# A change to a kernel

A Trainium2 kernel in raw Bass. Each change is traced through the code before it is run; then its result is given, and at the end why.

## The inputs

From the reference program:

~~~python
D_MODEL = 1024
BATCH = 1
SEQ = 256
DEPTH = 2
N_META = 16
D_MIX = D_MODEL
POOL_WIDTH = D_MIX // 4
POOL_WINDOWS = (2, 4, 8, 16)
POOL_GROUP = POOL_WIDTH // len(POOL_WINDOWS)
CONV_WIDTH = D_MIX // 4
CONV_K = 3
GLA_WIDTH = D_MIX // 2
GLA_HEADS = 4
GLA_DV = GLA_WIDTH // GLA_HEADS
GLA_DK = GLA_DV // 2
GLA_KW = GLA_HEADS * GLA_DK
GLA_GATE_RANK = 16
GLA_TAU = 16.0
GLA_CHUNK = 64
D_FF = 2816
FFN_RESID = 0.5
EPS = 1e-6
PROJ_SIZES = (POOL_WIDTH, CONV_WIDTH, CONV_WIDTH, CONV_WIDTH, GLA_KW, GLA_KW, GLA_WIDTH, GLA_GATE_RANK, GLA_WIDTH)
D_PROJ = sum(PROJ_SIZES)
kernel_name = 'hymba_pool_conv_gla_macaron_block'
_drawn_inputs = setup_inputs
def setup_inputs(seed: int = 0) -> dict:
    key = jax.random.key(seed)
    ks = jax.random.split(key, 22)
    f32 = jnp.float32
    nrm = lambda k, shape, s: jax.random.normal(k, shape, f32) * s
    gain = lambda k, shape: 1.0 + 0.02 * jax.random.normal(k, shape, f32)
    return {
        'x': nrm(ks[0], (BATCH, SEQ, D_MODEL), 1.0),
        'meta': nrm(ks[1], (N_META, D_MODEL), 1.0),
        'ffn1_pre': gain(ks[2], (DEPTH, D_MODEL)),
        'ffn1_post': gain(ks[3], (DEPTH, D_MODEL)),
        'ffn1_wg': nrm(ks[4], (DEPTH, D_MODEL, D_FF), D_MODEL ** -0.5),
        'ffn1_wu': nrm(ks[5], (DEPTH, D_MODEL, D_FF), D_MODEL ** -0.5),
        'ffn1_wd': nrm(ks[6], (DEPTH, D_FF, D_MODEL), D_FF ** -0.5),
        'mix_pre': gain(ks[7], (DEPTH, D_MODEL)),
        'mix_post': gain(ks[8], (DEPTH, D_MODEL)),
        'w_in': nrm(ks[9], (DEPTH, D_MODEL, D_PROJ), D_MODEL ** -0.5),
        'pool_w': nrm(ks[10], (DEPTH, len(POOL_WINDOWS), POOL_GROUP, POOL_GROUP), POOL_GROUP ** -0.5),
        'pool_scale': gain(ks[11], (DEPTH, POOL_WIDTH)),
        'conv_w': nrm(ks[12], (DEPTH, CONV_K, CONV_WIDTH), CONV_K ** -0.5),
        'gla_w2': nrm(ks[13], (DEPTH, GLA_GATE_RANK, GLA_KW), GLA_GATE_RANK ** -0.5),
        'gla_b2': nrm(ks[14], (DEPTH, GLA_KW), 0.01),
        'gla_norm': gain(ks[15], (DEPTH, GLA_WIDTH)),
        'w_out': nrm(ks[16], (DEPTH, D_MIX, D_MODEL), D_MIX ** -0.5),
        'ffn2_pre': gain(ks[17], (DEPTH, D_MODEL)),
        'ffn2_post': gain(ks[18], (DEPTH, D_MODEL)),
        'ffn2_wg': nrm(ks[19], (DEPTH, D_MODEL, D_FF), D_MODEL ** -0.5),
        'ffn2_wu': nrm(ks[20], (DEPTH, D_MODEL, D_FF), D_MODEL ** -0.5),
        'ffn2_wd': nrm(ks[21], (DEPTH, D_FF, D_MODEL), D_FF ** -0.5),
    }
def setup_inputs(seed=0):
    import zlib
    import numpy as np
    out = dict(_drawn_inputs(seed))
    spreads = {}
    factors = {'ffn1_post': 3.232,
     'mix_post': 2.691,
     'pool_scale': 12.181,
     'gla_b2': 8.0,
     'gla_norm': 13.593,
     'ffn2_pre': 4.072,
     'ffn2_post': 16.417}
    for name, (base, spread) in spreads.items():
        noise = np.random.default_rng([zlib.crc32(name.encode()), seed]).standard_normal(out[name].shape)
        drawn = base * np.exp(spread * noise) if base else spread * noise
        out[name] = __import__('jax').numpy.asarray(drawn.astype(out[name].dtype))
    for name, factor in factors.items():
        out[name] = (out[name] * factor).astype(out[name].dtype)
    return out
~~~

## The kernel

This version passes the check below. Parts that the changes do not touch are left out, as marked.

~~~python
from contextlib import ExitStack
import numpy as np
import concourse.bass as bass
from concourse import mybir
ALU = mybir.AluOpType
ACT = mybir.ActivationFunctionType
F32 = mybir.dt.float32
F32R = mybir.dt.float32r
I32 = mybir.dt.int32
U32 = mybir.dt.uint32
P = 128
NMETA = 16
D = 1024
KT = D // P
# ... lines 15 to 19 left out
RING = 4
UNIT = 2048
DOWN_K = (6, 6, 5, 5)
LAST_K = (4, 4, 4, 4, 4, 2)
# ... lines 24 to 30 stand in the diff
OUT = {name: n + 1 for n, name in enumerate(("q", "k", "pool", "cb", "cc", "cu", "g0", "g1"))}
EVACS = len(OUT)
POOL_WINDOWS = (2, 4, 8, 16)
# ... lines 34 to 38 left out
def shape_constants(T):
# ... lines 40 to 42 left out
    for g, w in enumerate(POOL_WINDOWS):
        at = P + (g // 2) * T
        c[(g % 2) * 64:(g % 2) * 64 + 64, at:at + T] = 1.0 / np.minimum(t + 1, w)
    s, t = np.arange(P)[:, None] % 32, np.arange(32)[None, :]
    at = P + 2 * T
# ... lines 48 to 52 left out
def trunk(nc, x, meta, ffn1_pre, ffn1_post, ffn1_wg, ffn1_wu, ffn1_wd, mix_pre, mix_post, w_in,
# ... lines 54 to 56 left out
    T = SEQ + NMETA
    DEPTH = w_in.shape[0]
    TAIL = T - 2 * P
    FFN_UNITS = 2 * GROUPS + 4 * len(DOWN_K)
    phases = []
    u0 = 0
    for layer in range(DEPTH):
        for kind in ("ffn1", "mix", "ffn2"):
            last = layer == DEPTH - 1
            phases.append(dict(
                kind=kind, layer=layer, u0=u0, b=len(phases),
                f=2 * layer + (kind == "ffn2"),
                m=layer,
                t_in=NMETA if last and kind == "ffn2" else 0,
                t_out=NMETA if last and kind != "ffn1" else 0))
            u0 += MIX_UNITS if kind == "mix" else FFN_UNITS
    NB = len(phases)
    def weights(ph):
        wg, wu, wd = (ffn1_wg, ffn1_wu, ffn1_wd) if ph["kind"] == "ffn1" else (ffn2_wg, ffn2_wu, ffn2_wd)
        tiled = lambda w: w[ph["layer"]].rearrange("(k p) n -> p k n", p=P)
        return tiled(wg), tiled(wu), tiled(wd)
    ctx = ExitStack()
    with ctx:
        def sb(name, shape, dt=F32):
            return ctx.enter_context(nc.sbuf_tensor(name, shape, dt))
        def sem(name):
            return ctx.enter_context(nc.semaphore(name))
        h = sb("h", [P, KT, T])
        x_hi = sb("x_hi", [P, KT, T], F32R)
        x_lo = sb("x_lo", [P, KT, T], F32R)
# ... lines 87 to 90 left out
        raw = sb("raw", [P, RING, UNIT])
        w_hi = sb("w_hi", [P, RING, UNIT], F32R)
        w_lo = sb("w_lo", [P, RING, UNIT], F32R)
        cst = sb("cst", [P, P + 2 * T + MASKED * 32])
        w_glow = sb("w_glow", [P, DEPTH * KT, NMETA])
# ... lines 96 to 101 stand in the diff
        wp = sb("wp", [P, DEPTH, 2, P])
        ident = cst[:, 0:P]
        inv_count = cst[:, P:P + 2 * T].rearrange("p (a t) -> p a t", a=2)
        r_mem = nc.dram_tensor("r_mem", [2 * DEPTH, 4, T // 4], F32, kind="Internal").ap()
        o_mem = nc.dram_tensor("o_mem", [DEPTH, HEADS, T], F32, kind="Internal").ap()
        sq_odd = sb("sq_odd", [P, 2, T])
        mean4 = sb("mean4", [P, T // 4])
        root4 = sb("root4", [P, T // 4])
# ... lines 110 to 112 left out
        def mask(n, rows, cols):
            at = P + 2 * T + n * 32
# ... lines 115 to 120 left out
        arena_at = nc.sbuf_base - arena_bytes
        laid = [0]
        def place(name, shape, dt=F32):
            n = 4 * int(np.prod(shape[1:]))
            t = nc.alloc_sbuf_tensor_at(name, shape, dt, offset=arena_at + laid[0])
            laid[0] += n
            assert laid[0] <= arena_bytes, (name, laid[0], arena_bytes)
            return t
# ... lines 129 to 135 stand in the diff
        par_rows = sq_odd[:, 0, 0:P]
        laid[0] = 0
        q = place("q", [P, 2, T])
# ... lines 139 to 169 left out
        ps = ctx.enter_context(nc.psum_tensor("ps", [P, 8, 512], F32))
        raw_in = [sem(f"raw_in{i}") for i in range(RING)]
        unit_hi = sem("unit_hi")
        unit_lo = sem("unit_lo")
        unit_used = sem("unit_used")
# ... lines 175 to 192 left out
        h_ready = sem("h_ready")
        xh_ready = sem("xh_ready")
        xl_ready = sem("xl_ready")
# ... lines 196 to 201 left out
        r_pre_in = sem("r_pre_in")
        o_stored = sem("o_stored")
        r_pre_out = sem("r_pre_out")
# ... lines 205 to 210 stand in the diff
        silu_done = sem("silu_done")
        up_evac = sem("up_evac")
        hid_mul = sem("hid_mul")
        hid_hi_ready = sem("hid_hi_ready")
        hid_lo_ready = sem("hid_lo_ready")
        pair_out = sem("pair_out")
# ... lines 217 to 266 left out
        C = {}
# ... lines 268 to 276 left out
        def col(name, layer, i):
            base, per = C[name]
            c = base + layer * per + i
            return par[:, c:c + 1]
        def load_rows(eng, name, src, per, landed):
# ... lines 282 to 286 left out
            eng.dma_start(par_rows[r0:r0 + DEPTH * per, :], by_tile).then_inc(landed, 16)
        def f32(ap):
            return ap.bitcast(F32)
        def quarters(x_, t0):
            return x_[:, t0:T].rearrange("p (j t) -> p j t", j=4)
        def squares(blk, pair):
            if phases[blk]["kind"] == "mix":
                return sq_odd if pair % 2 else dec[:, pair // 2]
            return sq_all[:, 2 * pair:2 * pair + 2]
        def spread(ph_t0, n):
# ... lines 297 to 302 stand in the diff
        def proj_from(ph, name):
            if name in ("q", "cb", "g0", "g1"):
                return ph["t_out"]
            return max(ph["t_out"] - 2, 0) if name in ("cc", "cu") else 0
# ... lines 307 to 309 left out
        def _(sp):
            def load(slot, value, *copies):
                sp.wait_ge(unit_lo, value)
                for dst, src in copies:
                    sp.dma_start(dst, src).then_inc(raw_in[slot], 16)
            def first_unit():
                wg, wu, _ = weights(phases[0])
                dst = raw[:, 0].rearrange("p (s k n) -> p s k n", s=2, k=4)
                sp.dma_start(meta_tok[:, :], meta).then_inc(meta_in, 16)
                for half in range(2):
# ... lines 320 to 322 left out
                    if half:
                        sp.dma_start(dst[:, 0, ks], wg[:, ks, 0:256]).then_inc(raw_in[0], 16)
                    sp.dma_start(dst[:, 1, ks], wu[:, ks, 0:256]).then_inc(raw_in[0] if half else first_up_in, 16)
# ... lines 326 to 340 left out
            for ph in phases:
# ... lines 342 to 384 left out
                else:
                    wi = w_in[layer].rearrange("(k p) n -> p k n", p=P)
                    wo = w_out[layer].rearrange("(k p) n -> p k n", p=P)
                    def block_unit(j, w, k0, nk, c0, n):
                        slot = (u0 + j) % RING
                        dst = raw[:, slot, 0:nk * n].rearrange("p (k n) -> p k n", k=nk)
# ... lines 391 to 405 left out
        def _(act):
# ... lines 407 to 415 left out
            load_table(ACT.Copy)
            def high(slot, n, arrived, free):
                act.wait_ge(raw_in[slot], arrived)
                act.wait_ge(unit_used, free)
                act.activation(w_hi[:, slot, 0:n], raw[:, slot, 0:n], ACT.Copy).then_inc(unit_hi, 1)
# ... lines 421 to 428 stand in the diff
            def pair_evac(blk, pair, bank, t0, sem_, count):
                src = ps[:, bank:bank + 2, 0:T - t0]
                mix = phases[blk]["kind"] == "mix"
                if pair < 3:
                    act.wait_ge(sem_, count)
                    dst = squares(blk, pair)
                    act.activation(dst[:, :, t0:T], src, ACT.Square).then_inc(sq_pair, 1)
                    act.activation(f[:, 2 * pair:2 * pair + 2, t0:T], src, ACT.Copy).then_inc(pair_out, 1)
                else:
                    if mix:
                        act.wait_ge(sq_used, phases[blk]["m"] + 1)
                    dst = squares(blk, 3)
                    act.wait_ge(tile_done, blk + 1)
# ... lines 442 to 447 stand in the diff
            def first_high():
                tiles = lambda w: w[:, 0].rearrange("p (s n) -> p s n", s=2)[:, :, 512:1024]
                act.wait_ge(raw_in[0], 32)
                act.activation(tiles(w_hi), tiles(raw), ACT.Copy).then_inc(unit_hi, 1)
# ... lines 452 to 471 left out
            for ph in phases:
                u0, layer, bnd, t0 = ph["u0"], ph["layer"], ph["b"], ph["t_in"]
                if bnd:
                    split_h(bnd, {"ffn1": "ffn1_pre", "mix": "mix_pre", "ffn2": "ffn2_pre"}[ph["kind"]], layer, t0)
                w4 = (T - t0) // 4
                act.wait_ge(ss_pre, bnd + 1)
                act.activation(mean4[:, 0:w4], ps[:, 4, 0:w4], ACT.Sqrt, bias=eps[:, :],
                               scale=1.0 / D).then_inc(pre_root, 1)
# ... lines 480 to 491 left out
                if ph["kind"] != "mix":
                    fi = ph["f"]
                    def group(parity, ua, i4, i32, idx, dst, first=False):
# ... lines 495 to 497 left out
                        act.wait_ge(gate_ready, idx)
# ... lines 499 to 502 left out
                        act.activation(dst, up[:, parity, :, t0:T], ACT.Copy).then_inc(hid_hi_ready, 1)
# ... lines 504 to 518 left out
                    for pair in range(KT // 2):
# ... lines 520 to 522 left out
                        for j in range(4):
                            u = d0 + 4 * pair + j + RING
                            if not last_pair:
# ... lines 526 to 531 stand in the diff
                    def ahead(j):
                        high_unit(u0 + j, UNIT)
                    def decays(j):
                        act.wait_ge(dec_arg, JOBS * m + j + 1)
                        n = T if j < TAILED or j == JOBS - 1 else 2 * P
                        if j == 0:
                            act.activation(inv_dec[:, :, :], dec[:, 0], ACT.Exp, scale=-1.0 / TAU).then_inc(inv_exp, 1)
# ... lines 539 to 541 left out
                    def scores_out(j):
                        act.wait_ge(job_mm, JOBS * m + j + 1)
                        bank = job_bank(j)
                        if j < JOBS - 2:
                            bs = 2 * BASE << (j - 1)
                            hf = bs // 2
                            for o in range(0, P, bs):
                                src = ps[o:o + hf, bank:bank + 2, 0:4 * hf].rearrange("p r (g t) -> p r g t", g=4)
                                dst = s_all[o:o + hf, :, :, o + hf:o + bs].rearrange("p c (a r) t -> p r (c a) t", r=2)
# ... lines 551 to 555 left out
                        else:
                            for c, at in ((0, 2 * P), (1, P)):
                                src = ps[:, bank:bank + 2, 2 * TAIL * c:2 * TAIL * (c + 1)]
# ... lines 559 to 626 left out
                    for n in range(2):
# ... lines 628 to 630 left out
                        if n == 0:
                            act.wait_ge(o_inv, m + 1)
                            act.dma_start(o_mem[m, :, t1:T], la[0:P:32, 1, t1:T]).then_inc(o_stored, 16)
# ... lines 634 to 637 left out
                    for a in range(4):
                        act.wait_ge(y_ready, 6 * m + a + 3)
                        high_y(x_hi[:, 4 + a, t1:T], y_head[:, a, t1:T])
                    ahead(13)
                    ahead(14)
                    load_table(ACT.Sqrt)
# ... lines 644 to 649 stand in the diff
                t_end = ph["t_out"] if ph["kind"] == "mix" else t0
                act.wait_ge(ss_post, bnd + 1)
                w4 = (T - t_end) // 4
                act.activation(mean4[:, 0:w4], ps[:, 3, 0:w4], ACT.Sqrt, bias=eps[:, :],
                               scale=1.0 / D).then_inc(post_root, 1)
        @block.vector
        def _(v_):
            own = [0]
            def mark(ins):
                ins.then_inc(dve, 1)
                own[0] += 1
                return own[0]
            def low(slot, n, count):
                v_.wait_ge(unit_hi, count)
                v_.tensor_tensor(w_lo[:, slot, 0:n], raw[:, slot, 0:n], f32(w_hi[:, slot, 0:n]), ALU.subtract)\
                  .then_inc(unit_lo, 1)
            def low_unit(u, n):
                low(u % RING, n, u + 1)
# ... lines 668 to 704 stand in the diff
                v_.reciprocal(root4[:, 0:w4], mean4[:, 0:w4]).then_inc(done, 1)
            def last_rows(u0):
                d0 = u0 + UP_UNITS
# ... lines 708 to 716 left out
                v_.wait_ge(unit_used, d0 + len(LAST_K) + RING)
# ... lines 718 to 722 left out
                for tt in range(2):
# ... lines 724 to 728 left out
                    v_.scalar_tensor_tensor(last_ms[:, tt, 0:1], moments[:, tt, 0:1], moments[:, tt, 0:1],
                                            moments[:, tt, 1:2], ALU.mult, ALU.add).then_inc(tok_ms, 1)
# ... lines 731 to 756 left out
            def first_low():
                tiles = lambda w: w[:, 0].rearrange("p (s n) -> p s n", s=2)[:, :, 512:1024]
                v_.wait_ge(unit_hi, 1)
                v_.tensor_tensor(tiles(w_lo), tiles(raw), f32(tiles(w_hi)), ALU.subtract).then_inc(unit_lo, 1)
# ... lines 761 to 766 left out
            v_.tensor_copy(par[:, 0:n_first], ps[:, 2, 0:n_first]).then_inc(par_ready, 1)
            v_.wait_ge(meta_tr, 1)
            v_.tensor_copy(h[:, :, 0:NMETA], ps[:, 3, 0:KT * NMETA].rearrange("p (k t) -> p k t", k=KT)).then_inc(meta_h, 1)
            def low_x(kk):
                v_.wait_ge(xh_ready, kk + 1)
                v_.scalar_tensor_tensor(x_lo[:, kk, :], h[:, kk, :], col("ffn1_pre", 0, kk),
                                        f32(x_hi[:, kk, :]), ALU.mult, ALU.subtract).then_inc(xl_ready, 1)
            def first_h(kk):
                v_.wait_ge(ends_tr, kk + 2)
                v_.tensor_copy(h[:, kk, NMETA:T], ps[:, 4 + kk % 4, 0:2 * P]).then_inc(h_ready, 1)
# ... lines 777 to 783 left out
            for kk in range(4):
                low_x(kk)
            for kk in range(4, KT):
                first_h(kk)
            low_unit(1, UNIT)
            for kk in range(4, KT):
# ... lines 790 to 797 stand in the diff
                if ph["kind"] != "mix":
# ... lines 799 to 811 stand in the diff
                    group(0, u0 + RING, 0, GROUPS * fi + 1, first=True)
                    with v_.Fori(0, GROUPS // 2) as i:
                        for g in (1, 2):
# ... lines 815 to 819 left out
                    for pair in range(KT // 2):
                        last_pair = pair == KT // 2 - 1
                        for j in range(4):
                            u = d0 + 4 * pair + j + RING
                            if not last_pair:
# ... lines 825 to 832 stand in the diff
                                             par[:, c0:c0 + DEPTH * KT].unsqueeze(2).to_broadcast([P, DEPTH * KT, NMETA]),
                                             ALU.mult).then_inc(glow_ready, 1)
                    t_end = t0
                else:
                    m, t_end = ph["m"], ph["t_out"]
                    t1, tz = t_end, proj_from(ph, "cc")
                    def ahead(j):
                        low_unit(u0 + j, UNIT)
# ... lines 841 to 876 left out
                    def k_decay(j):
# ... lines 878 to 882 left out
                        v_.tensor_tensor(keys(kd[:, j % 2]), keys(k), keys(d), ALU.mult).then_inc(k_dec, 1)
                    def take_scores(j):
                        v_.wait_ge(job_mm, JOBS * m + j + 1)
                        bank = job_bank(j)
                        src = ps[:, bank:bank + 2, 0:P].rearrange("p r (g t) -> p r g t", g=4)
# ... lines 888 to 896 left out
                    def low_y(n, kk, src):
                        v_.wait_ge(y_hi, 8 * m + n)
                        hi, lo = (yq_hi, yq_lo) if kk < 4 else (x_hi, x_lo)
                        v_.tensor_tensor(lo[:, kk, t1:T], src, f32(hi[:, kk, t1:T]), ALU.subtract).then_inc(y_lo, 1)
                    def out_of_psum(name, dst, bank, used, by=r_pre):
                        ta = proj_from(ph, name)
                        v_.wait_ge(unit_used, last_of(ph, used))
# ... lines 904 to 906 left out
                    for a in range(2):
                        w4 = T // 4
                        last = v_.tensor_scalar(la[:, a, :].rearrange("p (j t) -> p j t", j=4),
                                                ps[:, 4:8, a * w4:(a + 1) * w4], col("gla_b2", layer, a),
# ... lines 911 to 917 stand in the diff
                    v_.wait_ge(lt_step, 3 * m + 3)
                    flat = lambda x_: x_[:, :, :].rearrange("p a t -> p (a t)")
                    c = mark(v_.scalar_tensor_tensor(flat(la), flat(la), 0.0, flat(lt), ALU.min, ALU.subtract))
# ... lines 921 to 972 left out
                    for a in range(2):
                        v_.wait_ge(dve, c - 1 + a)
                        v_.tensor_tensor(c_cu[:, a, t1:T], c_cu[:, a, t1:T], c_b[:, a, t1:T], ALU.mult).then_inc(y_ready, 1)
# ... lines 976 to 981 left out
                    v_.reciprocal(la[:, 1, t1:T], la[:, 0, t1:T]).then_inc(o_inv, 1)
# ... lines 983 to 993 left out
                    for a in range(4):
                        v_.tensor_tensor(y_head[:, a, t1:T], y_head[:, a, t1:T], o_inverse[:, a, t1:T], ALU.mult)\
                          .then_inc(y_ready, 1)
# ... lines 997 to 1004 stand in the diff
                last.then_inc(pair_out, 1)
                invert(post_root, bnd + 1, post_inv, t_end)
                nx = phases[bnd + 1]
                new_h(bnd + 1, POST[ph["kind"]], PRE[nx["kind"]], layer, nx["layer"], t_end)
        @block.gpsimd
        def _(pool):
# ... lines 1011 to 1013 left out
            def add_squares(blk, pairs, t0):
                acc = squares(blk, 0)
                for pair in range(1, pairs):
                    pool.wait_ge(sq_pair, 5 * blk + pair + 1)
                    ins = pool.tensor_tensor(acc[:, :, t0:T], acc[:, :, t0:T], squares(blk, pair)[:, :, t0:T], ALU.add)
                    ins.then_inc(sq_step, 1)
# ... lines 1020 to 1023 left out
                pool.tensor_tensor(acc[:, 0, t0:T], acc[:, 0, t0:T], acc[:, 1, t0:T], ALU.add).then_inc(sq_acc, 1)
            step_ = [0]
            def add_h_squares(bnd, t0):
# ... lines 1027 to 1032 stand in the diff
                pool.wait_ge(sq_half, 2 * bnd)
                add(0, 2, 8).then_inc(sq_sum, 1)
                add(4, 5, 8).then_inc(sq_sum, 1)
                add(6, 7, 8).then_inc(sq_sum, 1)
            for ph in phases:
# ... lines 1038 to 1040 left out
                if ph["kind"] != "mix":
                    fi = ph["f"]
                    def group(parity, idx, dst_hi, dst_lo):
                        pool.wait_ge(silu_done, idx)
                        pool.wait_ge(up_evac, idx + 2)
                        pool.tensor_tensor(up[:, parity, :, t0:T], gate[:, parity, :, t0:T],
                                           up[:, parity, :, t0:T], ALU.mult).then_inc(hid_mul, 1)
# ... lines 1048 to 1117 left out
        def _(pe):
            def mm3(out_, wh, wl, xh, xl, first, last):
                pe.matmul(out_, wh, xh, start=first, stop=False)
                pe.matmul(out_, wh, xl, start=False, stop=False)
                return pe.matmul(out_, wl, xh, start=False, stop=last)
            def unit(slot, count, view, k_list, m_list, bank, xs, t0, k_first, k_last, high=None, low=None,
# ... lines 1124 to 1133 left out
                for n, ms_ in enumerate(m_sets):
                    for kk, kg in enumerate(k_list):
# ... lines 1136 to 1138 left out
                        if high:
                            pe.wait_ge(*high(kg))
# ... lines 1141 to 1155 left out
                last.then_inc(unit_used, 1)
            def up_view(slot):
                def view(w, kk, mm):
                    tiles = w[:, slot].rearrange("p (s k n) -> p s k n", s=2, k=4)
                    return tiles[:, mm // 2, kk, (mm % 2) * P:(mm % 2 + 1) * P]
                return view
            def k_view(slot, nk, n):
                def view(w, kk, mm):
                    return w[:, slot, 0:nk * n].rearrange("p (k n) -> p k n", k=nk)[:, kk, mm * P:(mm + 1) * P]
                return view
            def add_tile(bank, src, t0, first, last):
                w4 = (T - t0) // 4
                for j in range(4):
# ... lines 1169 to 1178 stand in the diff
                pe.wait_ge(sq_acc, blk + 1)
                if phases[blk]["kind"] == "mix":
                    pe.wait_ge(pair_out, 4 * blk + 2)
                add_tile(3, squares(blk, 0)[:, 0], t0, True, False)
                if phases[blk]["kind"] == "mix":
# ... lines 1184 to 1186 left out
            def sum_tile(blk, t0, n):
                pe.wait_ge(sq_pair, 5 * blk + 4 + n)
                last = add_tile(3, squares(blk, 3)[:, n], t0, False, n == 1)
                if n == 1:
                    last.then_inc(ss_post, 1)
            def opening(ph, view_of, t0):
                u0, bnd = ph["u0"], ph["b"]
                def first_token(mm):
                    return ph["t_out"] if ph["kind"] == "mix" and mm < 2 else t0
                def spread_pre():
                    pe.wait_ge(glow_out, ph["m"] + 1)
                    spread_roots(t0, pre_bc)
                def decay_gate():
                    pe.wait_ge(r_pre_out, ph["m"] + 1)
                    pe.wait_ge(mix_in, 96)
                    w4 = T // 4
                    for a in range(2):
                        for j in range(4):
                            rows_ = slice(32 * j, 32 * j + NMETA)
                            last = pe.matmul(ps[:, 4 + j, a * w4:(a + 1) * w4], w2[rows_, ph["layer"], a * P:(a + 1) * P],
                                             glow[rows_, :], start=True, stop=True)
                    last.then_inc(z_mm, 1)
                def with_low(j):
# ... lines 1210 to 1224 stand in the diff
                        view = view_of(j)
                        for kk in k_list:
                            kg = 4 * j + kk
                            pe.wait_ge(xh_ready, kg + 1)
                            for mm in range(4):
# ... lines 1230 to 1240 left out
                    pe.wait_ge(unit_lo, 1 + RING)
                    products(w_lo, 0, (2, 3))
                    with_low(0)
                    pe.wait_ge(unit_hi, 2)
                    products(w_hi, 1, range(4))
                    pe.wait_ge(unit_lo, 2 + RING)
# ... lines 1247 to 1268 stand in the diff
                        last = add_tile(4, f[:, kk], t0, kk == 0, kk == KT - 1)
                last.then_inc(ss_pre, 1)
                if ph["kind"] == "mix":
                    pe.wait_ge(glow_ready, 1)
                    w4 = T // 4
                    for kk in range(KT):
                        for j in range(4):
                            last = pe.matmul(ps[32 * j:32 * j + NMETA, 5, 0:w4], w_glow[:, ph["layer"] * KT + kk, :],
# ... lines 1277 to 1286 stand in the diff
                    nk, k0 = LAST_K[j], sum(LAST_K[:j])
                    o = ps[:, 4 + 2 * half + tt, :]
                    rows_ = slice(NMETA + tt * P, NMETA + (tt + 1) * P)
                    w = lambda w_, kk: w_[:, u % RING, kk * 512:(kk + 1) * 512]
                    pe.wait_ge(unit_lo, u + 1 + RING)
                    for kk in range(nk):
                        kg = k0 + kk
                        if half == 0 and tt == 0:
                            pe.wait_ge(*hid_tile(kg))
# ... lines 1296 to 1305 left out
                for half in range(2):
                    for j in range(n if half == 0 else n - 2):
                        products(half, j, 0)
                        products(half, j, 1).then_inc(unit_used, 1)
# ... lines 1310 to 1318 left out
            def stay_warm(bank, products):
                for _ in range(products):
                    pe.matmul(ps[:, bank, 0:T], ones[:, 0:P], ones[:, :], start=True, stop=True)
# ... lines 1322 to 1345 left out
            for ph in phases:
                u0, layer, bnd, t0 = ph["u0"], ph["layer"], ph["b"], ph["t_in"]
                xs = (x_hi, x_lo)
                if ph["kind"] != "mix":
# ... lines 1350 to 1370 left out
                    for pair in range(KT // 2):
# ... lines 1372 to 1375 left out
                        if pair >= 2:
                            pe.wait_ge(pair_out, 4 * bnd + pair - 1)
                        k0 = 0
                        for j, nk in enumerate(DOWN_K):
# ... lines 1380 to 1383 left out
                            if pair == 3 and j == 3:
                                kw = dict(m_sets=[[0], [1]], after=[tile_done])
                            unit(u % RING, u + 1 + RING, k_view(u % RING, nk, 256), range(k0, k0 + nk), range(2),
                                 4 + 2 * (pair % 2), hid, t0, 0, FT - 1, **kw)
# ... lines 1388 to 1394 stand in the diff
                    t_end = t1
                    names = [n_ for n_, _ in PROJ]
                    def part(name, bank, k0, k1):
                        u = u0 + 2 + names.index(name)
                        view = k_view(u % RING, 8, 256)
                        ta = proj_from(ph, name)
                        if k0 == 0:
                            pe.wait_ge(unit_lo, u + 1 + RING)
# ... lines 1403 to 1406 left out
                        if k1 == KT:
                            last.then_inc(unit_used, 1)
# ... lines 1409 to 1414 left out
                    def job(j):
                        bank = job_bank(j)
# ... lines 1417 to 1520 left out
                    y_waits = dict(high=lambda kg: (y_hi, 8 * m + kg + 1), low=lambda kg: (y_lo, 8 * m + kg + 1))
# ... lines 1522 to 1524 left out
                    pe.wait_ge(og_done, m + 1)
                    out_unit(12, 4)
# ... lines 1527 to 1540 stand in the diff
def kernel(**inputs):
    import concourse.bacc as bacc
    from concourse.bass_utils import run_bass_kernel_spmd
# ... lines 1544 to 1552 left out
~~~

## The check

Each version is built for the chip and then run in the instruction-level simulator with its race detector on. The run must end, and the outputs must be finite and agree with the reference within bounds. A version can fail by a data race, a semaphore race, a deadlock, NaN or inf, wrong values, a read of memory that it has not written, or a refusal by the build. The simulator fills memory that was never written with NaN and refuses most reads of bytes that still belong to an earlier tile.

## Change 1, to the kernel above

~~~diff
--- before.py
+++ after.py
@@ -24,7 +24,9 @@
 LOG_DECAY_MIN = -50.0
 MIX_UNITS = 14
 TAU = 16.0
-WARM_START, WARM_BOUNDARY = 4, 3
+WARM_START = 4
+ORDER = (0, 1, 4, 5, 6, 7, 2, 3)
+AHEAD = (2, 3)
 C_QK = 1024
 C_GLOW = 2048
 PROJ = (("v0", 1536), ("v1", 1792), ("pool", 0), ("cb", 256), ("cc", 512), ("cu", 768), ("g0", 2064), ("g1", 2320))
@@ -96,6 +98,8 @@
         ones = sb("ones", [P, T])
         par = sb("par", [P, P])
         r_pre = sb("r_pre", [P, T])
+        r_post = sb("r_post", [P, T])
+        both_gains = sb("both_gains", [P, len(AHEAD) * (3 * DEPTH - 1)])
         eps = sb("eps", [P, 1])
         tables = sb("tables", [P, 32])
         w2 = sb("w2", [P, DEPTH, 256])
@@ -129,7 +133,9 @@
         hid_hi = place("hid_hi", [P, FT, T], F32R)
         hid_lo = place("hid_lo", [P, FT, T], F32R)
         gate = place("gate", [P, 2, 2, T])
+        low_at = arena_at + laid[0]
         up = place("up", [P, 2, 2, T])
+        up_lo = nc.alloc_sbuf_tensor_at("up_lo", [P, 4, T], F32R, offset=low_at)
         laid[0] = 0
         x_tok = place("x_tok", [P, 2, D])
         meta_tok = place("meta_tok", [NMETA, D])
@@ -205,6 +211,14 @@
         post_root = sem("post_root")
         post_inv = sem("post_inv")
         post_bc = sem("post_bc")
+        post_scaled = sem("post_scaled")
+        r_post_out = sem("r_post_out")
+        gains_ready = sem("gains_ready")
+        old_hi = sem("old_hi")
+        old_lo = sem("old_lo")
+        old_mm = sem("old_mm")
+        out_mm = sem("out_mm")
+        out_scaled = sem("out_scaled")
         eps_set = sem("eps_set")
         dve = sem("dve")
         gate_ready = sem("gate_ready")
@@ -297,6 +311,15 @@
             w = (T - ph_t0) // 4
             src = ps[:, 4:8, 0:w]
             return src if n == 1 else src.unsqueeze(1).to_broadcast([P, n, 4, w])
+        def lows(ph):
+            return x_lo if ph["kind"] == "mix" else up_lo
+        def spread_post(ph_t0):
+            return ps[:, 2:6, 0:(T - ph_t0) // 4]
+        POST = {"ffn1": "ffn1_post", "mix": "mix_post", "ffn2": "ffn2_post"}
+        PRE = {"ffn1": "ffn1_pre", "mix": "mix_pre", "ffn2": "ffn2_pre"}
+        def both(bnd, n):
+            c = len(AHEAD) * bnd + n
+            return both_gains[:, c:c + 1]
         def last_of(ph, what):
             return ph["u0"] + what + 1 + RING
         UP_UNITS = 2 * GROUPS
@@ -421,8 +444,14 @@
             def high_unit(u, n):
                 high(u % RING, n, 32 * (u // RING + 1), u + 1)
             def split_h(bnd, gain, layer, t0):
-                for kk in range(KT):
-                    act.wait_ge(h_ready, 8 * bnd + kk + 1)
+                act.wait_ge(post_scaled, bnd)
+                act.activation(quarters(r_post, t0), spread_post(t0), ACT.Copy).then_inc(r_post_out, 1)
+                for n, kk in enumerate(ORDER):
+                    act.wait_ge(h_ready, 8 * bnd + n + 1)
+                    if n == 0:
+                        act.wait_ge(old_mm, bnd)
+                    if kk == AHEAD[0]:
+                        act.wait_ge(out_mm, bnd)
                     act.activation(x_hi[:, kk, t0:T], h[:, kk, t0:T], ACT.Copy,
                                    scale=col(gain, layer, kk)).then_inc(xh_ready, 1)
                     act.activation(f[:, kk, t0:T], h[:, kk, t0:T], ACT.Square).then_inc(sq_ready, 1)
@@ -442,6 +471,16 @@
                     act.activation(dst[:, 0, t0:T], src[:, 0], ACT.Square).then_inc(sq_pair, 1)
                     act.wait_ge(sem_, count)
                     act.activation(dst[:, 1, t0:T], src[:, 1], ACT.Square).then_inc(sq_pair, 1)
+            def high_ahead(ph, t0):
+                nx = phases[ph["b"] + 1]
+                act.wait_ge(gains_ready, 1)
+                for n, kk in enumerate(AHEAD):
+                    act.activation(x_hi[:, n, t0:T], h[:, kk, t0:T], ACT.Copy,
+                                   scale=col(PRE[nx["kind"]], nx["layer"], kk)).then_inc(old_hi, 1)
+                act.wait_ge(pair_out, 4 * ph["b"] + 2)
+                for n, kk in enumerate(AHEAD):
+                    act.activation(x_hi[:, 2 + n, t0:T], f[:, kk, t0:T], ACT.Copy,
+                                   scale=both(ph["b"], n)).then_inc(old_hi, 1)
             def high_x(kk):
                 act.wait_ge(h_ready, kk + 1)
                 act.activation(x_hi[:, kk, :], h[:, kk, :], ACT.Copy, scale=col("ffn1_pre", 0, kk)).then_inc(xh_ready, 1)
@@ -526,6 +565,8 @@
                                 high_unit(u, DOWN_K[j] * 256)
                             elif j < 3 and bnd < NB - 1:
                                 high_unit(u, UNIT)
+                        if pair == 2:
+                            high_ahead(ph, t0)
                         pair_evac(bnd, pair, 4 + 2 * (pair % 2), t0, unit_used, last_of(ph, UP_UNITS + 4 * pair + 3))
                 else:
                     m, t1 = ph["m"], ph["t_out"]
@@ -644,6 +685,7 @@
                     ahead(15)
                     for pair in range(2):
                         pair_evac(bnd, pair, 2 * pair, t1, unit_used, last_of(ph, 11))
+                    high_ahead(ph, t1)
                     ahead(16)
                     pair_evac(bnd, 2, 4, t1, half_done, m + 1)
                     pair_evac(bnd, 3, 6, t1, unit_used, last_of(ph, 13))
@@ -668,37 +710,62 @@
             def tok(r, a, t0):
                 return r[:, t0:T].unsqueeze(1).to_broadcast([P, a, T - t0])
             def new_h(bnd, post, pre, layer, layer_pre, t0):
-                def low_x(kk):
-                    v_.wait_ge(xh_ready, 8 * bnd + kk + 1)
+                def low_x(n):
+                    kk = ORDER[n]
+                    v_.wait_ge(xh_ready, 8 * bnd + n + 1)
                     v_.scalar_tensor_tensor(x_lo[:, kk, t0:T], h[:, kk, t0:T], col(pre, layer_pre, kk),
                                             f32(x_hi[:, kk, t0:T]), ALU.mult, ALU.subtract).then_inc(xl_ready, 1)
                 c = {}
-                def scale(kk, n):
-                    v_.wait_ge(pair_out, 4 * (bnd - 1) + kk // 2 + 1)
-                    fq = f[:, kk, t0:T].rearrange("p (j t) -> p j t", j=4) if n == 1 else \
-                        f[:, kk:kk + 2, t0:T].rearrange("p k (j t) -> p k j t", j=4)
-                    c[kk] = c[kk + n - 1] = mark(v_.tensor_tensor(fq, fq, spread(t0, n), ALU.mult))
                 def add(kk):
-                    v_.wait_ge(dve, c[kk])
+                    if kk == ORDER[0]:
+                        v_.wait_ge(post_scaled, bnd)
+                    else:
+                        v_.wait_ge(dve, c[kk])
                     v_.scalar_tensor_tensor(h[:, kk, t0:T], f[:, kk, t0:T], col(post, layer, kk),
                                             h[:, kk, t0:T], ALU.mult, ALU.add).then_inc(h_ready, 1)
+                def scale_pair(kk):
+                    v_.wait_ge(pair_out, 4 * (bnd - 1) + kk // 2 + 1)
+                    c[kk] = c[kk + 1] = mark(v_.tensor_tensor(f[:, kk:kk + 2, t0:T], f[:, kk:kk + 2, t0:T],
+                                                              tok(r_post, 2, t0), ALU.mult))
                 v_.wait_ge(post_bc, bnd)
-                for kk in range(KT):
-                    if kk < 2:
-                        scale(kk, 1)
-                    elif kk % 2 == 0:
-                        scale(kk, 2)
-                    add(kk)
-                for kk in range(6):
-                    low_x(kk)
+                v_.wait_ge(pair_out, 4 * (bnd - 1) + 1)
+                v_.tensor_tensor(quarters(f[:, 0], t0), quarters(f[:, 0], t0), spread_post(t0), ALU.mult)\
+                  .then_inc(post_scaled, 1)
+                add(0)
+                v_.wait_ge(r_post_out, bnd)
+                c[1] = mark(v_.tensor_tensor(f[:, 1, t0:T], f[:, 1, t0:T], r_post[:, t0:T], ALU.mult))
+                add(1)
+                for n in range(2, KT, 2):
+                    scale_pair(ORDER[n])
+                    add(ORDER[n])
+                    add(ORDER[n + 1])
+                v_.wait_ge(out_mm, bnd)
+                if phases[bnd]["kind"] == "mix":
+                    tq = phases[bnd]["t_out"]
+                    v_.tensor_tensor(q[:, :, tq:T], ps[:, 6:8, tq:T], tok(r_post, 2, tq), ALU.mult).then_inc(out_scaled, 1)
+                else:
+                    v_.tensor_tensor(gate[:, 0, :, t0:T], ps[:, 6:8, 0:T - t0], tok(r_post, 2, t0), ALU.mult)\
+                      .then_inc(out_scaled, 1)
+                for n in range(6):
+                    low_x(n)
                 invert(pre_root, bnd + 1, pre_inv, phases[bnd]["t_in"])
                 if phases[bnd]["kind"] == "mix":
                     v_.wait_ge(pre_inv, bnd + 1)
                     v_.wait_ge(glow_mm, phases[bnd]["m"] + 1)
                     w4 = T // 4
                     v_.tensor_tensor(glow, ps[:, 5, 0:w4], root4[:, 0:w4], ALU.mult).then_inc(glow_out, 1)
-                for kk in range(6, KT):
-                    low_x(kk)
+                for n in range(6, KT):
+                    low_x(n)
+            def low_ahead(ph, t0):
+                nx, lo = phases[ph["b"] + 1], lows(ph)
+                for n, kk in enumerate(AHEAD):
+                    v_.wait_ge(old_hi, 4 * ph["b"] + n + 1)
+                    v_.scalar_tensor_tensor(lo[:, n, t0:T], h[:, kk, t0:T], col(PRE[nx["kind"]], nx["layer"], kk),
+                                            f32(x_hi[:, n, t0:T]), ALU.mult, ALU.subtract).then_inc(old_lo, 1)
+                for n, kk in enumerate(AHEAD):
+                    v_.wait_ge(old_hi, 4 * ph["b"] + n + 3)
+                    v_.scalar_tensor_tensor(lo[:, 2 + n, t0:T], f[:, kk, t0:T], both(ph["b"], n),
+                                            f32(x_hi[:, 2 + n, t0:T]), ALU.mult, ALU.subtract).then_inc(old_lo, 1)
             def invert(root, count, done, t0):
                 w4 = (T - t0) // 4
                 v_.wait_ge(root, count)
@@ -790,8 +857,6 @@
                 low_x(kk)
             low_unit(2, UNIT)
             invert(pre_root, 1, pre_inv, 0)
-            POST = {"ffn1": "ffn1_post", "mix": "mix_post", "ffn2": "ffn2_post"}
-            PRE = {"ffn1": "ffn1_pre", "mix": "mix_pre", "ffn2": "ffn2_pre"}
             for ph in phases:
                 u0, layer, bnd, t0 = ph["u0"], ph["layer"], ph["b"], ph["t_in"]
                 low_unit(u0 + 3, UNIT)
@@ -799,13 +864,19 @@
                     fi = ph["f"]
                     def group(parity, ua, i4, idx, first=False):
                         low(ua % RING, UNIT, i4 + (ua + 1))
+                        g_src = ps[:, 4 * parity:4 * parity + 2, 0:T - t0]
+                        if first and bnd:
+                            v_.wait_ge(unit_used, i4 + (ua + 2))
+                            v_.wait_ge(out_scaled, bnd)
+                            n = mark(v_.tensor_tensor(gate[:, 0, :, t0:T], g_src, gate[:, 0, :, t0:T], ALU.add))
+                            v_.wait_ge(dve, n)
+                            g_src = gate[:, 0, :, t0:T]
                         if first:
                             v_.wait_ge(r_pre_in, 16 * (fi + 1))
                         v_.wait_ge(unit_used, i4 + (ua + 2))
                         v_.wait_ge(hid_lo_ready, idx)
                         bank = 4 * parity
-                        v_.tensor_tensor(gate[:, parity, :, t0:T], ps[:, bank:bank + 2, 0:T - t0],
-                                         tok(r_pre, 2, t0), ALU.mult).then_inc(gate_ready, 1)
+                        v_.tensor_tensor(gate[:, parity, :, t0:T], g_src, tok(r_pre, 2, t0), ALU.mult).then_inc(gate_ready, 1)
                         v_.tensor_tensor(up[:, parity, :, t0:T], ps[:, bank + 2:bank + 4, 0:T - t0],
                                          tok(r_pre, 2, t0), ALU.mult).then_inc(up_evac, 1)
                         low((ua + 1) % RING, UNIT, i4 + (ua + 2))
@@ -825,8 +896,16 @@
                                 low_unit(u, DOWN_K[j] * 256)
                             elif j < 3 and bnd < NB - 1:
                                 low_unit(u, UNIT)
+                        if pair == 2:
+                            low_ahead(ph, t0)
                         if bnd == 0 and pair == 1:
                             other_parameters()
+                            for n in range(NB - 1):
+                                c1 = C[POST[phases[n]["kind"]]][0] + KT * phases[n]["layer"] + AHEAD[0]
+                                c2 = C[PRE[phases[n + 1]["kind"]]][0] + KT * phases[n + 1]["layer"] + AHEAD[0]
+                                last = v_.tensor_tensor(both_gains[:, len(AHEAD) * n:len(AHEAD) * (n + 1)],
+                                                        par[:, c1:c1 + len(AHEAD)], par[:, c2:c2 + len(AHEAD)], ALU.mult)
+                            last.then_inc(gains_ready, 1)
                             v_.wait_ge(glow_in, 16 * DEPTH)
                             c0 = C["mix_pre"][0]
                             v_.tensor_tensor(w_glow[:, :, :], w_glow[:, :, :],
@@ -911,7 +990,10 @@
                                                 TAU * LOG_DECAY_MIN, ALU.add, ALU.max)
                     last.then_inc(z_out, 1)
                     v_.wait_ge(unit_used, last_of(ph, 1))
-                    v_.scalar_tensor_tensor(q[:, :, t1:T], ps[:, 0:2, t1:T], 0.125, tok(r_pre, 2, t1), ALU.mult, ALU.mult)\
+                    v_.wait_ge(out_scaled, bnd)
+                    c = mark(v_.tensor_tensor(q[:, :, t1:T], ps[:, 0:2, t1:T], q[:, :, t1:T], ALU.add))
+                    v_.wait_ge(dve, c)
+                    v_.scalar_tensor_tensor(q[:, :, t1:T], q[:, :, t1:T], 0.125, tok(r_pre, 2, t1), ALU.mult, ALU.mult)\
                       .then_inc(m_evac, 1)
                     v_.wait_ge(r2_out, m + 1)
                     out_of_psum("k", k[:, :, :], 2, 1, by=r_sq)
@@ -997,8 +1079,10 @@
                         if a > 0:
                             low_y(a + 4, 3 + a, y_head[:, a - 1, t1:T])
                     low_y(8, 7, y_head[:, 3, t1:T])
-                    for j in range(12, 17):
+                    for j in range(12, 16):
                         ahead(j)
+                    low_ahead(ph, t1)
+                    ahead(16)
                 for n in range(2):
                     v_.wait_ge(sq_pair, 5 * bnd + 4 + n)
                     last = v_.tensor_copy(f[:, 6 + n, t_end:T], ps[:, 6 + n, 0:T - t_end])
@@ -1027,6 +1111,7 @@
                 def add(dst, src, of_h):
                     pool.wait_ge(sq_ready, 8 * bnd + src + 1)
                     pool.wait_ge(h_ready, 8 * bnd + of_h)
+                    dst, src = ORDER[dst], ORDER[src]
                     return pool.tensor_tensor(f[:, dst, t0:T], f[:, dst, t0:T], f[:, src, t0:T], ALU.add)
                 add(0, 1, 4).then_inc(sq_half, 1)
                 add(2, 3, 6).then_inc(sq_half, 1)
@@ -1169,10 +1254,10 @@
                     ins = pe.matmul(ps[32 * j:32 * j + 32, bank, 0:w4], ones[:, 0:32],
                                     src[:, t0 + j * w4:t0 + (j + 1) * w4], start=first, stop=last)
                 return ins
-            def spread_roots(t0, done):
+            def spread_roots(t0, done, bank=4):
                 w4 = (T - t0) // 4
                 for j in range(4):
-                    ins = pe.matmul(ps[:, 4 + j, 0:w4], ones[32 * j:32 * j + 1, 0:P], root4[32 * j:32 * j + 1, 0:w4],
+                    ins = pe.matmul(ps[:, bank + j, 0:w4], ones[32 * j:32 * j + 1, 0:P], root4[32 * j:32 * j + 1, 0:w4],
                                     start=True, stop=True)
                 ins.then_inc(done, 1)
             def sum_pairs(blk, t0):
@@ -1210,15 +1295,25 @@
                     view = view_of((u0 + j) % RING)
                     for kk in range(4):
                         kg = 4 * j + kk
-                        if ph["kind"] == "mix" and kg == 2:
+                        pe.wait_ge(xl_ready, kg + 1)
+                        for mm in range(4):
+                            last = pe.matmul(ps[:, mm, 0:T], view(w_hi, kk, mm), x_lo[:, kg, :],
+                                             start=False, stop=kg == KT - 1)
+                    last.then_inc(unit_used, 1)
+                def low_products():
+                    for n, kg in enumerate(ORDER):
+                        if ph["kind"] == "mix" and n == 2:
                             spread_pre()
-                        if ph["kind"] == "mix" and kg == 5:
+                        if ph["kind"] == "mix" and n == 5:
                             decay_gate()
-                        pe.wait_ge(xl_ready, 8 * bnd + kg + 1)
-                        for mm in range(4):
+                        view = view_of((u0 + kg // 4) % RING)
+                        pe.wait_ge(xl_ready, 8 * bnd + n + 1)
+                        for mm in range(2 if kg in AHEAD else 0, 4):
                             ta = first_token(mm)
-                            last = pe.matmul(ps[:, mm, ta - t0:T - t0], view(w_hi, kk, mm), x_lo[:, kg, ta:T],
-                                             start=False, stop=kg == KT - 1)
+                            last = pe.matmul(ps[:, mm, ta - t0:T - t0], view(w_hi, kg % 4, mm), x_lo[:, kg, ta:T],
+                                             start=False, stop=kg == (7 if mm < 2 else AHEAD[-1]))
+                        if kg == 7:
+                            last.then_inc(unit_used, 1)
                     last.then_inc(unit_used, 1)
                 def first_units():
                     def products(w, j, k_list):
@@ -1247,22 +1342,22 @@
                     products(w_lo, 1, range(4))
                 if bnd == 0:
                     first_units()
-                for j in range(2 if bnd else 0):
-                    slot = (u0 + j) % RING
-                    view = view_of(slot)
-                    pe.wait_ge(unit_lo, u0 + j + 1 + RING)
-                    for kk in range(4):
-                        kg = 4 * j + kk
-                        pe.wait_ge(xh_ready, 8 * bnd + kg + 1)
-                        for mm in range(4):
-                            ta = first_token(mm)
-                            o = ps[:, mm, ta - t0:T - t0]
-                            pe.matmul(o, view(w_hi, kk, mm), x_hi[:, kg, ta:T], start=kg == 0, stop=False)
-                            pe.matmul(o, view(w_lo, kk, mm), x_hi[:, kg, ta:T], start=False, stop=False)
                 if bnd:
+                    pe.wait_ge(r_post_out, bnd)
+                    pe.wait_ge(unit_lo, u0 + 2 + RING)
+                for n, kg in enumerate(ORDER if bnd else ()):
+                    view = view_of((u0 + kg // 4) % RING)
+                    pe.wait_ge(xh_ready, 8 * bnd + n + 1)
+                    for mm in range(2 if kg in AHEAD else 0, 4):
+                        ta = first_token(mm)
+                        o = ps[:, mm, ta - t0:T - t0]
+                        pe.matmul(o, view(w_hi, kg % 4, mm), x_hi[:, kg, ta:T], start=n == 0 and mm >= 2, stop=False)
+                        pe.matmul(o, view(w_lo, kg % 4, mm), x_hi[:, kg, ta:T], start=False, stop=False)
+                if bnd:
+                    pe.wait_ge(out_scaled, bnd)
                     for n in range(3):
                         pe.wait_ge(sq_sum, 3 * (bnd - 1) + n + 1)
-                        last = add_tile(4, f[:, (0, 4, 6)[n]], t0, n == 0, n == 2)
+                        last = add_tile(4, f[:, ORDER[(0, 4, 6)[n]]], t0, n == 0, n == 2)
                 else:
                     pe.wait_ge(sq_ready, KT)
                     for kk in range(KT):
@@ -1277,10 +1372,18 @@
                                              h[:, kk, j * w4:(j + 1) * w4], start=kk == 0, stop=kk == KT - 1)
                     last.then_inc(glow_mm, 1)
                 if bnd:
-                    with_low(0)
-                    with_low(1)
+                    low_products()
                 else:
                     with_low(1)
+            def ahead_of(ph, nx, m_list, src, tile, bank):
+                view = up_view(nx["u0"] % RING) if nx["kind"] != "mix" else k_view(nx["u0"] % RING, 4, 512)
+                ta = nx["t_out"] if nx["kind"] == "mix" else nx["t_in"]
+                at = ta - nx["t_in"]
+                n, kk, lo = 2 * src + tile, AHEAD[tile], lows(ph)
+                for mm in m_list:
+                    last = mm3(ps[:, bank + mm, at:at + T - ta], view(w_hi, kk, mm), view(w_lo, kk, mm), x_hi[:, n, ta:T],
+                               lo[:, n, ta:T], tile == 0, src == 1 and tile == 1)
+                return last
             def last_down(d0, hid_tile, ups):
                 def products(half, j, tt):
                     u = d0 + len(LAST_K) * half + j
@@ -1388,7 +1491,6 @@
                             k0 += nk
                     sum_pairs(bnd, t0)
                     sum_tile(bnd, t0, 0)
-                    sum_tile(bnd, t0, 1)
                     t_end = t0
                 else:
                     m, t1 = ph["m"], ph["t_out"]
@@ -1527,14 +1629,19 @@
                     out_unit(13, 4, m_sets=[[0, 1], [2], [3]], after=[half_done, tile_done])
                     sum_pairs(bnd, t1)
                     sum_tile(bnd, t1, 0)
-                    sum_tile(bnd, t1, 1)
-                stay_warm(2, 1)
-                pe.wait_ge(post_root, bnd + 1)
-                stay_warm(3, 1)
+                nx = phases[bnd + 1]
+                pe.wait_ge(unit_lo, nx["u0"] + 1 + RING)
+                pe.wait_ge(old_lo, 4 * bnd + 2)
+                ahead_of(ph, nx, [0], 0, 0, 0)
+                sum_tile(bnd, t_end, 1)
+                ahead_of(ph, nx, [1], 0, 0, 0)
+                ahead_of(ph, nx, [0, 1], 0, 1, 0).then_inc(old_mm, 1)
                 pe.wait_ge(post_inv, bnd + 1)
                 pe.wait_ge(pair_out, 4 * bnd + 4)
-                spread_roots(t_end, post_bc)
-                stay_warm(3, WARM_BOUNDARY)
+                spread_roots(t_end, post_bc, 2)
+                pe.wait_ge(old_lo, 4 * bnd + 4)
+                ahead_of(ph, nx, [0, 1], 1, 0, 6)
+                ahead_of(ph, nx, [0, 1], 1, 1, 6).then_inc(out_mm, 1)
 _INS = ["x", "meta", "ffn1_pre", "ffn1_post", "ffn1_wg", "ffn1_wu", "ffn1_wd", "mix_pre", "mix_post", "w_in",
         "pool_w", "pool_scale", "conv_w", "gla_w2", "gla_b2", "gla_norm", "w_out",
         "ffn2_pre", "ffn2_post", "ffn2_wg", "ffn2_wu", "ffn2_wd"]
~~~

### Trace

1. Hunks in diff order.
   - Constants: ORDER = (0,1,4,5,6,7,2,3), AHEAD = (2,3); WARM_BOUNDARY goes.
   - Buffers: r_post, both_gains [P,10]; up_lo [P,4,T] laid over `up`.
   - Semaphores: post_scaled, r_post_out, gains_ready, old_hi, old_lo, old_mm, out_mm, out_scaled.
   - Helpers: lows, spread_post (banks 2-5), both.
   - ScalarE: split_h copies r_post and follows ORDER; high_ahead fills x_hi[0:4].
   - VectorE: new_h reordered; out_scaled into q or gate[:,0]; low_ahead; first group and q add the parked part; both_gains built.
   - GpSimd: square sums mapped through ORDER.
   - TensorE: spread_roots takes a bank; low_products replaces with_low after phase 0; opening follows ORDER; ahead_of writes banks 0,1 and 6,7; the boundary stay_warm calls and the post_root wait go.

2. Is up_lo written over live `up`? `up` is 4·T words, and up_lo is 4·T words. low_ahead waits `old_hi`, which follows pair_evac(1) on ScalarE, which waits for down units of pair 1. Those consume all hidden tiles, whose producers read `up`. PE finishes with up_lo by out_mm, and the next phase's arena writes come after out_mm on VectorE. This closes.

3. Do high_ahead and low_ahead read the old h and the unscaled f? low_ahead waits old_hi 4b+1..4b+4 on VectorE, and the adds and scale_pair come later in that queue. ScalarE waits `pair_out, 4 * ph["b"] + 2`, so f[2], f[3] exist. In bnd 0, gains_ready comes at VectorE pair 1, before the pair 2 wait, so there is no cycle. The body of other_parameters is not printed, so whether it fences its own write of par cannot be seen. NB-1 = 5 boundaries of 2 columns give 10, as allocated.

4. PSUM at the boundary. Banks 0,1: in a mix phase these are pair 0's output, copied out by ScalarE before high_ahead, and PE waits old_lo. In an FFN the last group (10, parity 0) was evacuated before the down matmuls could use it. Banks 2-5: spread_roots waits post_inv (after the Sqrt read of bank 3) and `pair_out, 4 * bnd + 4`. Banks 6,7 are written after the same wait. VectorE reads 2-5 first, then post_scaled lets ScalarE copy them, and PE rewrites banks 2,3 only after r_post_out. Banks 4-7 are rewritten after out_scaled, which covers the read of 6,7. No collision is left there.

5. Accumulation and arithmetic. ahead_of starts banks 0,1 at tile 0, column `at`: for the last mix ta = 16, t_in = 0, so columns 16:272; opening with mm < 2 uses ta-t0 = 16 too, and `start=n == 0 and mm >= 2` keeps the earlier sum. Bank 3's sum_tile lies in another bank. The result is W·pre·h_old + r_post·W·pre·post·f, added in group or in q before r_pre. The algebra holds for t0 = 0 and 16.

6. x_hi reuse. Slots 0,1 are rewritten after old_mm; slot 2 after `out_mm`, then slot 3. x_lo is rewritten by low_x after VectorE's out_mm wait. The squares order maps positions 0,4,6 on both GpSimd and PE. These close.

7. Can the boundary deadlock? PE waits unit_lo of nx.u0. In an FFN, pair 3 splits units d0+16..18 = nx.u0..+2, whose slots come free during pair 3. In a mix, ahead(14) is nx unit 0, before low_ahead. out_mm needs nothing from later VectorE work. No cycle appears.

8. Next is the unit_used count. Removed with_low gave one increment after unit u0's low products and one after unit u0+1's. The meaning follows from `last_of`: unit u0 done is the value u0+1+RING = u0+5. `high_unit` calls `high(u % RING, n, 32 * (u // RING + 1), u + 1)`, so splitting unit u0+4 into the slot of u0 waits exactly unit_used ≥ u0+5.
   In low_products the trips are n = 0..7 with kg = 0,1,4,5,6,7,2,3. At n = 5, kg = 7, `last.then_inc(unit_used, 1)` makes the value u0+5. Then n = 6 and 7 (kg 2, 3) run with `view = view_of((u0 + kg // 4) % RING)`, which is unit u0, and read `view(w_hi, kg % 4, mm)` for mm = 2, 3. So the first increment announces u0's slot as free while four matmuls still read it. It is unit u0+1 that is finished at that point.

9. Does something else hold ScalarE back? high waits only raw_in and unit_used. raw for u0+4 is fetched once unit_lo of u0 has passed, which PE itself required earlier. On the FFN path ScalarE has passed ss_pre, which precedes low_products. Most of its lines 480-502 are left out, but VectorE's first group begins `low(ua % RING, UNIT, ...)`, which waits for that split before gate_ready, so the split of ua = u0+4 must precede ScalarE's gate_ready wait. pre_inv cannot cover it either: VectorE issues invert before `for n in range(6, KT): low_x(n)`, and kg 2, 3 wait for those very low_x results (xl_ready 8·bnd+7, +8).
   Concretely, ScalarE writes w_hi[:, u0 % 4, 0:2048] after u0+5, while PE reads columns of that slot after the same increment. No printed wait orders the write behind the read. VectorE's w_lo rewrite is harmless, since w_lo products ended in the opening loop. The gate evacuation waits u0+6 and is unaffected.

10. Could the missing ScalarE lines use a higher count for the first group? The printed high_unit and VectorE's i4+(ua+2) for "both units done" fit ua+1 for the split, as in the former scheme. The unseen line is not guessed further. The Trainium skill's overview states that engines run in parallel and are ordered only by semaphores, so the unordered write stands as a hazard.

11. Weighing: the boundary's new PSUM and arena accesses close on out_mm, r_post_out and out_scaled. The early unit_used increment does not close, and it recurs at each opening after phase 0. The forecast is a data race on w_hi between ScalarE's split of unit u0+4 and PE's low products for tiles 2 and 3, first met at the second phase's opening or, failing that, an FFN's.

Verdict before the run: it fails with a data race (chance of passing: 14 in 100).

### Result

The version failed with a data race.

~~~text
RaceCondition: Single-core race (core 0)
WRITE(w_hi) without proper synchronization with prior op READ(w_hi) which is PE instruction #1827, but this WRITE is only synchronized with PE instructions through #1826.
Prior Instruction I-4452 :  PE Matmult wait:S[xl_ready]>=15 out=[dt.float32@ps_set+1024:[[4096, 128], [1, 272]]] in=[dt.float32r@x_lo_set+544:[[2176, 128], [1, 272]], dt.float32r@w_hi_set+5376:[[8192, 128], [1, 128]]] start_tensor_calc=False stop_tensor_calc=False tile_size=(128, 128) tile_position=(0, 0) 
Current Instruction I-877 : ACT Activation wait:S[unit_used]>=43 out=[dt.float32r@w_hi_set+4096:[[8192, 128], [1, 2048]]] in=[dt.float32@raw_set+4096:[[8192, 128], [1, 2048]], 0, 1, 0] func=ActivationFunctionType.Copy  update:S[unit_hi]++1
~~~

## Trying a fix

Step 8 found this fault. PE's read at `w_hi_set+5376` is slot 2, tile 2, mm = 2 (4096 + 1024 + 256), under `xl_ready` 15 = 8 + 7. ACT's write waits `unit_used` 43 = 38 + 5, counted one instruction before that read, by the `kg == 7` increment.

~~~diff
--- before.py
+++ after.py
@@ -1302,5 +1302,5 @@
                     last.then_inc(unit_used, 1)
                 def low_products():
-                    for n, kg in enumerate(ORDER):
+                    for n, kg in enumerate((0, 1, 4, 5, 6, 2, 3, 7)):
                         if ph["kind"] == "mix" and n == 2:
                             spread_pre()
@@ -1308,10 +1308,10 @@
                             decay_gate()
                         view = view_of((u0 + kg // 4) % RING)
-                        pe.wait_ge(xl_ready, 8 * bnd + n + 1)
+                        pe.wait_ge(xl_ready, 8 * bnd + ORDER.index(kg) + 1)
                         for mm in range(2 if kg in AHEAD else 0, 4):
                             ta = first_token(mm)
                             last = pe.matmul(ps[:, mm, ta - t0:T - t0], view(w_hi, kg % 4, mm), x_lo[:, kg, ta:T],
-                                             start=False, stop=kg == (7 if mm < 2 else AHEAD[-1]))
-                        if kg == 7:
+                                             start=False, stop=kg == KT - 1)
+                        if kg == AHEAD[-1]:
                             last.then_inc(unit_used, 1)
                     last.then_inc(unit_used, 1)
~~~

Tile 7 now comes last, so the first increment follows every read of unit u0 and the second follows unit u0+1. Both remain increments of 1, and all four banks stop at tile 7. The waits for tiles 2 and 3 need only `low_x` results that VectorE issues without either increment, and `decay_gate` keeps its place, so no cycle appears. The remaining risk is a second fault in the later boundaries, which the first run never reached. Chance of passing: 82 in 100.

The patched version passed the check.

The pass confirms that, with tile 7 last, the two counts follow the last reads of units u0 and u0+1; the patched version was not run on a chip. This cures the fault and keeps the rest of the change. It gives up running tile 7's low products before those of tiles 2 and 3, which now come first with their `xl_ready` waits. No other printed place shows the same slip.

## Why change 1 failed

The rule comes from the code's own slot count: `high_unit` asks for u + 1, so the value u + 1 of `unit_used` declares the slot for unit u free, and by `last_of` that value is reached when unit u - RING, the slot's earlier holder, is used up. Before the change `with_low(0)` and `with_low(1)` each finished one unit's four tiles before its increment. The Trainium skill's overview says that engines meet only through semaphores, so only a wait could hold the split back, and the message finds none that does. A chip could load overwritten weights (not run).

The trace in hindsight. Step 8 decided it, and it holds: it found both the early increment and the four matmuls left behind it. Step 11 placed the race at the second phase's opening, and the message confirms that phase.

The result settles step 10's doubt for the mix path: the split does wait the lower count. Step 9 argued from the FFN group around left-out ScalarE lines, whereas the reported pair is in the mix phase; the FFN openings share `low_products`, and their race is likely but not named by the message. Step 3 left `other_parameters` open. The patched version keeps those lines and passed.

To carry over. When a loop over weight tiles is reordered, recheck each counting semaphore that frees ring slots: the increment that brings the count to the value a refill waits for must follow the last read of the unit that holds that slot, not merely the last read of some unit, unless another wait holds the refill back.
